# Moving the first weight cast to GpSimd and rescheduling the statistics of the final norm on the Vector engine

A Trainium2 kernel in raw Bass, reviewed for correctness before it was run.

## The reference

~~~python
import math
import jax
import jax.numpy as jnp
from jax import lax
import numpy as np
D_MODEL = 1024
BATCH = 1
SEQ = 256
DEPTH = 2
ATT_HEADS = 4
ATT_HEAD_DIM = 64
ATT_WIDTH = ATT_HEADS * ATT_HEAD_DIM
DILATED_PATTERNS = ((128, 1), (512, 4), (2048, 16))
POOL_WINDOWS = (2, 4, 8, 16)
POOL_GROUP_DIM = 64
POOL_WIDTH = len(POOL_WINDOWS) * POOL_GROUP_DIM
DN_HEADS = 4
DN_HEAD_DIM = 128
DN_WIDTH = DN_HEADS * DN_HEAD_DIM
DN_CONV = 4
DN_CHUNK = 64
MIX_WIDTH = ATT_WIDTH + POOL_WIDTH + DN_WIDTH
IN_SPLITS = (ATT_WIDTH, ATT_WIDTH, ATT_WIDTH, POOL_WIDTH,
             DN_WIDTH, DN_WIDTH, DN_WIDTH, DN_WIDTH, DN_HEADS, DN_HEADS)
IN_WIDTH = sum(IN_SPLITS)
D_FF = 2816
ROPE_THETA = 10000.0
EPS = 1e-6
kernel_name = "hybrid_dilated_pool_deltanet_macaron"
def rms_norm(x, w):
    xf = x.astype(jnp.float32)
    y = xf * lax.rsqrt(jnp.mean(xf * xf, axis=-1, keepdims=True) + EPS)
    return (y * w).astype(x.dtype)
def swiglu(h, w_gate, w_up, w_down):
    return (jax.nn.silu(h @ w_gate) * (h @ w_up)) @ w_down
def rotary_tables(positions, dim):
    inv_freq = ROPE_THETA ** (-jnp.arange(0, dim, 2, dtype=jnp.float32) / dim)
    ang = positions.astype(jnp.float32)[..., None] * inv_freq
    return jnp.cos(ang)[:, :, None, :], jnp.sin(ang)[:, :, None, :]
def apply_rope(t, cos, sin):
    t1, t2 = jnp.split(t.astype(jnp.float32), 2, axis=-1)
    return jnp.concatenate([t1 * cos - t2 * sin, t2 * cos + t1 * sin], axis=-1).astype(t.dtype)
def dilated_window_attention(q, k, v, window, dilation):
    B, S, H, E = q.shape
    n = window // dilation
    span = n * dilation
    L = -(-S // span) * span
    M = L // dilation
    nb = M // n
    def to_blocks(t):
        t = jnp.pad(t, ((0, 0), (0, L - S), (0, 0), (0, 0)))
        return t.reshape(B, nb, n, dilation, H, E)
    def with_prev(t):
        prev = jnp.pad(t, ((0, 0), (1, 0), (0, 0), (0, 0), (0, 0), (0, 0)))[:, :-1]
        return jnp.concatenate([prev, t], axis=2)
    qb = to_blocks(q)
    kk = with_prev(to_blocks(k))
    vv = with_prev(to_blocks(v))
    s = jnp.einsum('bcqrhe,bckrhe->bcrhqk', qb, kk).astype(jnp.float32) / math.sqrt(E)
    qi = jnp.arange(n)[:, None]
    ki = jnp.arange(2 * n)[None, :]
    dist = n + qi - ki
    blk = jnp.arange(nb)[:, None, None]
    valid = (dist >= 0) & (dist <= n) & ((blk - 1) * n + ki >= 0)
    s = jnp.where(valid[None, :, None, None], s, -jnp.inf)
    m = jnp.max(s, axis=-1, keepdims=True)
    p = jnp.exp(s - m)
    den = jnp.sum(p, axis=-1, keepdims=True)
    o = jnp.einsum('bcrhqk,bckrhe->bcqrhe', (p / den).astype(vv.dtype), vv)
    lse = (m + jnp.log(den))[..., 0]
    o = o.reshape(B, L, H, E)[:, :S]
    lse = lse.transpose(0, 1, 4, 2, 3).reshape(B, L, H)[:, :S]
    return o, lse
def dilated_attention(q, k, v):
    outs, lses = [], []
    for window, dilation in DILATED_PATTERNS:
        o, lse = dilated_window_attention(q, k, v, window, dilation)
        outs.append(o)
        lses.append(lse)
    wts = jax.nn.softmax(jnp.stack(lses, axis=0), axis=0)
    y = sum(wts[i][..., None] * outs[i].astype(jnp.float32) for i in range(len(outs)))
    return y.astype(q.dtype)
def multiscale_pool(u, pool_w, pool_scale):
    B, S, _ = u.shape
    G = len(POOL_WINDOWS)
    ug = u.reshape(B, S, G, POOL_GROUP_DIM)
    cs = jnp.cumsum(ug.astype(jnp.float32), axis=1)
    t = jnp.arange(S)
    pooled = []
    for g, w in enumerate(POOL_WINDOWS):
        csg = cs[:, :, g]
        lower = jnp.pad(csg, ((0, 0), (w, 0), (0, 0)))[:, :S]
        count = jnp.minimum(t + 1, w).astype(jnp.float32)[None, :, None]
        pooled.append((csg - lower) / count)
    pooled = jnp.stack(pooled, axis=2) - ug.astype(jnp.float32)
    y = jnp.einsum('bsgc,gcd->bsgd', pooled.astype(u.dtype), pool_w)
    return y.reshape(B, S, POOL_WIDTH) * pool_scale
def causal_depthwise_conv(u, w):
    K = w.shape[0]
    up = jnp.pad(u, ((0, 0), (K - 1, 0), (0, 0)))
    return lax.conv_general_dilated(up, w[:, None, :], window_strides=(1,), padding='VALID',
                                    dimension_numbers=('NWC', 'WIO', 'NWC'),
                                    feature_group_count=u.shape[-1])
def l2_normalize(t):
    tf = t.astype(jnp.float32)
    return tf * lax.rsqrt(jnp.sum(tf * tf, axis=-1, keepdims=True) + EPS)
def chunk_gated_delta_rule(q, k, v, g, beta):
    B, S, H, Dk = q.shape
    Dv = v.shape[-1]
    C = DN_CHUNK
    N = S // C
    to_c = lambda t: t.astype(jnp.float32).reshape(B, N, C, H, -1).transpose(1, 0, 3, 2, 4)
    qc, kc, vc = to_c(q), to_c(k), to_c(v)
    beta = beta.astype(jnp.float32).reshape(B, N, C, H).transpose(1, 0, 3, 2)
    g = jnp.cumsum(g.astype(jnp.float32).reshape(B, N, C, H).transpose(1, 0, 3, 2), axis=-1)
    kb = kc * beta[..., None]
    vb = vc * beta[..., None]
    lower = jnp.tril(jnp.ones((C, C), dtype=bool))
    strict = jnp.tril(jnp.ones((C, C), dtype=bool), -1)
    diff = g[..., :, None] - g[..., None, :]
    decay = jnp.where(lower, jnp.exp(jnp.where(lower, diff, 0.0)), 0.0)
    A = jnp.where(strict, jnp.einsum('nbhid,nbhjd->nbhij', kb, kc) * decay, 0.0)
    eye = jnp.eye(C, dtype=jnp.float32)
    T = lax.linalg.triangular_solve(eye + A, jnp.broadcast_to(eye, A.shape),
                                    left_side=True, lower=True)
    u = T @ vb
    w = T @ (kb * jnp.exp(g)[..., None])
    intra = jnp.where(lower, jnp.einsum('nbhid,nbhjd->nbhij', qc, kc) * decay, 0.0)
    def step(state, xs):
        q_i, k_i, u_i, w_i, g_i, a_i = xs
        v_new = u_i - w_i @ state
        o = (q_i * jnp.exp(g_i)[..., None]) @ state + a_i @ v_new
        g_last = g_i[..., -1]
        k_dec = k_i * jnp.exp(g_last[..., None] - g_i)[..., None]
        state = state * jnp.exp(g_last)[..., None, None] + jnp.einsum('bhck,bhcv->bhkv', k_dec, v_new)
        return state, o
    state0 = jnp.zeros((B, H, Dk, Dv), dtype=jnp.float32)
    _, o = lax.scan(step, state0, (qc, kc, u, w, g, intra))
    return o.transpose(1, 0, 3, 2, 4).reshape(B, S, H, Dv)
def gated_deltanet(q, k, v, z, b, a, conv_w, a_log, dt_bias, norm_w):
    B, S, _ = q.shape
    qkv = jax.nn.silu(causal_depthwise_conv(jnp.concatenate([q, k, v], axis=-1), conv_w))
    q, k, v = jnp.split(qkv, 3, axis=-1)
    q = l2_normalize(q.reshape(B, S, DN_HEADS, DN_HEAD_DIM)) * (DN_HEAD_DIM ** -0.5)
    k = l2_normalize(k.reshape(B, S, DN_HEADS, DN_HEAD_DIM))
    v = v.reshape(B, S, DN_HEADS, DN_HEAD_DIM)
    beta = jax.nn.sigmoid(b.astype(jnp.float32))
    g = -jnp.exp(a_log.astype(jnp.float32)) * jax.nn.softplus(a.astype(jnp.float32) + dt_bias)
    o = chunk_gated_delta_rule(q, k, v, g, beta)
    o = rms_norm(o, norm_w) * jax.nn.silu(z.reshape(B, S, DN_HEADS, DN_HEAD_DIM).astype(jnp.float32))
    return o.reshape(B, S, DN_WIDTH).astype(z.dtype)
def setup_inputs(seed: int = 0) -> dict:
    key = jax.random.key(seed)
    ks = jax.random.split(key, 24)
    nrm = lambda kk, shape, fan_in: jax.random.normal(kk, shape, jnp.float32) * (fan_in ** -0.5)
    gain = lambda kk, shape: 1.0 + 0.05 * jax.random.normal(kk, shape, jnp.float32)
    L = DEPTH
    x = jax.random.normal(ks[0], (BATCH, SEQ, D_MODEL), jnp.float32)
    positions = jnp.broadcast_to(jnp.arange(SEQ, dtype=jnp.int32), (BATCH, SEQ))
    dt = jnp.exp(jax.random.uniform(ks[12], (L, DN_HEADS), jnp.float32,
                                    math.log(1e-3), math.log(1e-1)))
    dt_bias = dt + jnp.log(-jnp.expm1(-dt))
    a_log = jnp.log(jax.random.uniform(ks[11], (L, DN_HEADS), jnp.float32, 1.0, 16.0))
    return {
        "x": x,
        "positions": positions,
        "ffn1_norm": gain(ks[1], (L, D_MODEL)),
        "ffn1_w_gate": nrm(ks[2], (L, D_MODEL, D_FF), D_MODEL),
        "ffn1_w_up": nrm(ks[3], (L, D_MODEL, D_FF), D_MODEL),
        "ffn1_w_down": nrm(ks[4], (L, D_FF, D_MODEL), D_FF),
        "mix_norm": gain(ks[5], (L, D_MODEL)),
        "w_in": nrm(ks[6], (L, D_MODEL, IN_WIDTH), D_MODEL),
        "pool_w": nrm(ks[7], (L, len(POOL_WINDOWS), POOL_GROUP_DIM, POOL_GROUP_DIM), POOL_GROUP_DIM),
        "pool_scale": gain(ks[8], (L, POOL_WIDTH)),
        "dn_conv_w": nrm(ks[9], (L, DN_CONV, 3 * DN_WIDTH), DN_CONV),
        "dn_a_log": a_log,
        "dn_dt_bias": dt_bias,
        "dn_out_norm": gain(ks[13], (L, DN_HEAD_DIM)),
        "w_out": nrm(ks[14], (L, MIX_WIDTH, D_MODEL), MIX_WIDTH),
        "ffn2_norm": gain(ks[15], (L, D_MODEL)),
        "ffn2_w_gate": nrm(ks[16], (L, D_MODEL, D_FF), D_MODEL),
        "ffn2_w_up": nrm(ks[17], (L, D_MODEL, D_FF), D_MODEL),
        "ffn2_w_down": nrm(ks[18], (L, D_FF, D_MODEL), D_FF),
        "final_norm": gain(ks[19], (D_MODEL,)),
    }
def reference(x, positions, ffn1_norm, ffn1_w_gate, ffn1_w_up, ffn1_w_down, mix_norm, w_in,
              pool_w, pool_scale, dn_conv_w, dn_a_log, dn_dt_bias, dn_out_norm, w_out,
              ffn2_norm, ffn2_w_gate, ffn2_w_up, ffn2_w_down, final_norm):
    B, S, _ = x.shape
    cos, sin = rotary_tables(positions, ATT_HEAD_DIM)
    split_at = np.cumsum(IN_SPLITS)[:-1].tolist()
    for l in range(DEPTH):
        h = rms_norm(x, ffn1_norm[l])
        x = x + 0.5 * swiglu(h, ffn1_w_gate[l], ffn1_w_up[l], ffn1_w_down[l])
        h = rms_norm(x, mix_norm[l])
        proj = h @ w_in[l]
        aq, ak, av, pu, dq, dk, dv, dz, db, da = jnp.split(proj, split_at, axis=-1)
        aq = apply_rope(aq.reshape(B, S, ATT_HEADS, ATT_HEAD_DIM), cos, sin)
        ak = apply_rope(ak.reshape(B, S, ATT_HEADS, ATT_HEAD_DIM), cos, sin)
        av = av.reshape(B, S, ATT_HEADS, ATT_HEAD_DIM)
        ya = dilated_attention(aq, ak, av).reshape(B, S, ATT_WIDTH)
        yb = multiscale_pool(pu, pool_w[l], pool_scale[l])
        yc = gated_deltanet(dq, dk, dv, dz, db, da, dn_conv_w[l], dn_a_log[l],
                            dn_dt_bias[l], dn_out_norm[l])
        x = x + jnp.concatenate([ya, yb, yc], axis=-1) @ w_out[l]
        h = rms_norm(x, ffn2_norm[l])
        x = x + 0.5 * swiglu(h, ffn2_w_gate[l], ffn2_w_up[l], ffn2_w_down[l])
    return rms_norm(x, final_norm)
_drawn_inputs = setup_inputs
def setup_inputs(seed=0):
    import zlib
    import numpy as np
    out = dict(_drawn_inputs(seed))
    spreads = {}
    factors = {}
    for name, (base, spread) in spreads.items():
        noise = np.random.default_rng([zlib.crc32(name.encode()), seed]).standard_normal(out[name].shape)
        drawn = base * np.exp(spread * noise) if base else spread * noise
        out[name] = jnp.asarray(drawn.astype(out[name].dtype))
    for name, factor in factors.items():
        out[name] = (out[name] * factor).astype(out[name].dtype)
    return out
~~~

## The kernel before

This version passed the check below.

Parts that the change does not touch are left out, as marked.

~~~python
import math
from contextlib import ExitStack
import numpy as np
import concourse.bass as bass
from concourse import mybir
F32 = mybir.dt.float32
F32R = mybir.dt.float32r
I32 = mybir.dt.int32
ALU = mybir.AluOpType
ACT = mybir.ActivationFunctionType
AX = mybir.AxisListType
P = 128
D_MODEL = 1024
SEQ = 256
DEPTH = 2
D_FF = 2816
EPS = 1e-6
HALVES = SEQ // P
KT = D_MODEL // P
TILES = D_FF // P
NW = 512
TURN_ORDER = ((0, 0), (1, 0), (0, 1), (1, 1))
ROW_ORDER = ((0, 0), (0, 1), (1, 0), (1, 1))
SPLIT_ORDER = (0, 2, 1, 3, 4, 6, 5, 7)
# ... lines 25 to 29 left out
ATT_HEADS, ATT_DIM = 4, 64
ATT_SCALE = ATT_DIM ** -0.5
PATTERNS = ((128, 1), (512, 4), (2048, 16))
POOL_WINDOWS = (2, 4, 8, 16)
POOL_DIM = 64
DN_HEADS = 4
DN_SCALE = 128 ** -0.5
TAPS = 4
UNITS = HALVES * DN_HEADS
ROPE_THETA = 10000.0
COL_AQ, COL_DQ, COL_DK, COL_DV, COL_DZ, IN_WIDTH = 0, 1024, 1536, 2048, 2560, 3080
GATES = 2 * DN_HEADS
SLOTS = 6
OUT_PIECES = KT
OUT_ORDER = (2, 3, 0, 1, 4, 5, 6, 7)
POS_QK, POS_V, POS_Z, POS_LATE, FIRST_OUT = 6, 14, 18, 22, 24
ATT_EARLY = 6
ATT_BANKS = (0, 1, 2, 0, 1, 2, 2, 3)
GATE_PIECES = (4, 5)
WITH_GATES = P + 4
MIX_SLOTS = [0, 1, 3, 4, 2, 5] + [1, 3, 4, 2, 5, 0] * 2 + [1, 3, 4, 2, 0, 1] + [5, 3, 4, 2, 0, 1, 5, 2]
MIX_PIECES = len(MIX_SLOTS)
assert MIX_PIECES == FIRST_OUT + OUT_PIECES
FFN_PIECES = 3 * TILES
LAYER_PIECES = 2 * FFN_PIECES + MIX_PIECES
NEWTON_ENTRIES = 12 * DEPTH
MIX_BASE = FFN_PIECES
FFN_BASE = (0, FFN_PIECES + MIX_PIECES)
STAGE_BASE = (FFN_BASE[0], MIX_BASE, FFN_BASE[1])
SLOT_USES_MIX = [MIX_SLOTS.count(s) for s in range(SLOTS)]
SLOT_USES_FFN = TILES // 2
SLOT_USES = [2 * SLOT_USES_FFN + n for n in SLOT_USES_MIX]
# ... lines 62 to 68 left out
LN_EXP, SILU = "natural_log_exp_and_others", "silu_and_others"
LEVELS = (2, 4, 8, 16)
Z_LEVELS = 2
TRIG_STEPS = 4
WARM = 4
KEEP = 5
N_LEVELS = len(LEVELS) + 2
HALF = P // 2
BLOCKS = [slice(0, HALF), slice(HALF, P)]
QUARTER = P // 4
QUARTERS = [slice(QUARTER * i, QUARTER * (i + 1)) for i in range(4)]
EVEN = HALF // 2
C_IDENT = 0
C_ONES = C_IDENT + P
C_FIRST = C_ONES + P
C_FREQ = C_FIRST
C_TRI = C_FREQ + ATT_DIM // 2
C_NEG = C_TRI + P
C_PAIR = C_NEG + P
C_LEVEL = C_PAIR + HALF
C_ATT = C_LEVEL + EVEN * len(LEVELS)
C_POOL = C_ATT + 3 * P
C_END = C_POOL + len(POOL_WINDOWS) * (SEQ + P)
R_CONV = 0
R_PSCALE = R_CONV + TAPS * 3 * DN_HEADS
R_ONORM = R_PSCALE + 2
R_END = R_ONORM + 1
# ... lines 96 to 127 left out
def build(nc, x, positions, ffn1_norm, ffn1_w_gate, ffn1_w_up, ffn1_w_down, mix_norm, w_in, pool_w,
# ... lines 129 to 131 left out
    with ctx:
        def sb(name, shape, dt=F32):
            return ctx.enter_context(nc.sbuf_tensor(name, shape, dt))
        def signal(name, per_layer=0, start=0):
            return Signal(ctx.enter_context(nc.semaphore(name)), per_layer, start)
        cst = sb("cst", [P, C_END])
        xr = sb("xr", [P, HALVES, D_MODEL])
        X = sb("X", [P, KT, 2, SEQ], F32R)
        Xh, Xl = X[:, :, 0, :], X[:, :, 1, :]
        raw = sb("raw", [P, SLOTS, D_MODEL])
        Wh = sb("Wh", [P, SLOTS, KT * WITH_GATES], F32R)
        Wl = sb("Wl", [P, SLOTS, KT * WITH_GATES], F32R)
        gate_raw = sb("gate_raw", [P, DEPTH, KT, GATES])
# ... lines 145 to 147 left out
        hid = sb("hid", [P, 2, SEQ])
        stat = sb("stat", [P, HALVES, 8])
        bias = sb("bias", [P, 1])
        prm_rows = sb("prm_rows", [R_END, DEPTH, P])
# ... lines 152 to 161 left out
        QK = sb("QK", [P, DN_HEADS, 2, SEQ])
        VT = sb("VT", [P, DN_HEADS, SEQ])
        SZ = sb("SZ", [P, DN_HEADS, SEQ])
        early = sb("early", [P, 10 * 256])
        V = early[:, 0:1024].rearrange("p (u d) -> p u d", u=UNITS)
# ... lines 167 to 170 left out
        xs = early[:, 0:KT * SEQ].rearrange("p (k t) -> p k t", k=KT)
        big = sb("big", [P, HALVES, D_MODEL])
        dec = sb("dec", [P, UNITS, P])
        grow = sb("grow", [P, UNITS, P])
# ... lines 175 to 180 left out
        PM = sb("PM", [P, UNITS, P])
# ... lines 182 to 206 left out
        R1, QS = Dm[:, 0:4, :], Dm[:, 4:8, :]
        Yf = PM
        def with_gates(t):
            a, b = (MIX_SLOTS[i] for i in GATE_PIECES)
            return t[:, a:b + 1:b - a, :].rearrange("p s (k c) -> p s k c", k=KT)
        gates_of = gate_raw[:, :, :, :].rearrange("p l k (s e) -> p l s k e", s=2)
        squares = [t[:, :, :].rearrange("p a t -> p (a t)") for t in (gact, hid)]
        bank = [ctx.enter_context(nc.psum_tensor(f"bank{i}", [P, NW], F32)) for i in range(8)]
        acc = [[bank[0], bank[1]], [bank[2], bank[3]]]
        gbank, ubank = [bank[4], bank[6]], [bank[5], bank[7]]
        xbank = ([bank[0], bank[6], bank[1], bank[2]], [bank[4], bank[5], bank[6], bank[7]],
                 [bank[0], bank[6], bank[1], bank[2]])
        rbank = (bank[0], bank[3], bank[0])
        def xt(n, k):
            return xbank[n][k // 2][:, (k % 2) * SEQ:(k % 2 + 1) * SEQ]
        ident = cst[:, C_IDENT:C_IDENT + P]
        tri = cst[:, C_TRI:C_TRI + P]
        neg = cst[:, C_NEG:C_NEG + P]
        ones = cst[:, C_ONES:C_ONES + P]
        att_mask = cst[:, C_ATT:C_ATT + 3 * P]
        ident_made = signal("ident_made")
        x_in = [signal(f"x_in{c}") for c in range(HALVES)]
        masks_in = signal("masks_in")
        rows_in = signal("rows_in")
        up_first = signal("up_first")
        small_in = signal("small_in")
        zeroed = signal("zeroed")
        prm_turned = signal("prm_turned")
        prm_copied = signal("prm_copied")
        norm_first_in = signal("norm_first_in")
        norms_in = signal("norms_in")
        norms_turned = signal("norms_turned")
        pos_in = signal("pos_in")
        trig_step = signal("trig_step")
        out_dve = signal("out_dve")
        out_act = signal("out_act")
        root_dve = signal("root_dve")
        out_written = signal("out_written")
        landed = [signal(f"landed{s}", 16 * SLOT_USES[s]) for s in range(SLOTS)]
        hi_cast = signal("hi_cast", LAYER_PIECES)
        lo_cast = signal("lo_cast", LAYER_PIECES, SLOTS)
        out_used = signal("out_used", OUT_PIECES)
        norm_w_in = signal("norm_w_in")
        x_new = signal("x_new", 12)
        ss_done = signal("ss_done", 12)
        var_done = signal("var_done", 6)
        ln_done = signal("ln_done", 6)
        rs_done = signal("rs_done", 6)
        newton = signal("newton", 12)
# ... lines 256 to 376 left out
        FFN = ((ffn1_w_gate, ffn1_w_up, ffn1_w_down), (ffn2_w_gate, ffn2_w_up, ffn2_w_down))
# ... lines 378 to 387 left out
        def _(sp):
            for c in range(HALVES):
                sp.dma_start(xr[:, c, :], x[0, c * P:(c + 1) * P, :]).then_inc(x_in[c].sem, 16)
            def load(layer, index, s, src, dst):
                sp.wait_ge(*lo_cast.at(layer, index - SLOTS + 1))
                sp.dma_start(dst, src).then_inc(landed[s].sem, 16)
            def load_tile(layer, f, t, par, first=False):
                gate, up, down = FFN[f]
# ... lines 396 to 398 left out
                load(layer, t * 3 + (base + 1), s + 1, cols(up, layer, t * P), piece(raw, s + 1))
                load(layer, t * 3 + (base + (4 if first else 2)), s + 2, down[layer, bass.ds(t * P, P), :], raw[:, s + 2, :])
            def load_ffn(layer, f):
                if f == 1:
                    gate, up, down = FFN[f]
                    for s in (3, 4, 0, 1, 5, 2):
# ... lines 405 to 407 left out
                        src = (cols(gate, layer, t * P), cols(up, layer, t * P), down[layer, t * P:(t + 1) * P, :])[j]
                        sp.dma_start(raw[:, s, :] if j == 2 else piece(raw, s), src).then_inc(landed[s].sem, 16)
                else:
                    load_tile(layer, f, 0, 0)
# ... lines 412 to 417 left out
            for layer in range(DEPTH):
                load_ffn(layer, 0)
                for i in range(MIX_PIECES):
# ... lines 421 to 423 left out
                    if i < FIRST_OUT:
                        h, j = divmod(i - POS_QK, 2)
                        first = (COL_AQ + i * P if i < ATT_EARLY else (COL_DQ, COL_DK)[j] + h * P if i < POS_V
                                 else COL_DV + (i - POS_V) * P if i < POS_Z else COL_DZ + (i - POS_Z) * P if i < POS_LATE
                                 else COL_AQ + (i - POS_LATE + ATT_EARLY) * P)
                        src, dst = cols(w_in, layer, first), piece(raw, s)
                    else:
                        k = OUT_ORDER[i - FIRST_OUT]
                        src, dst = w_out[layer, k * P:(k + 1) * P, :], raw[:, s, :]
                    sp.dma_start(dst, src).then_inc(landed[s].sem, 16)
                load_ffn(layer, 1)
            sp.dma_start(norm_w[:, :], final_norm.partition_broadcast(P)).then_inc(norm_w_in.sem, 16)
# ... lines 436 to 440 left out
        def _(pool):
            one = pool.to_reg(1.0)
            def made(op):
                op.then_inc(ident_made.sem, 1)
            made(nc.gpsimd.memset(ident, 0.0))
            made(nc.gpsimd.memset(ones, 1.0))
            pool.wait_ge(ident_made.sem, 2)
            made(nc.gpsimd.affine_select(out=ident.unsqueeze(1), in_=ident.unsqueeze(1), compare_op=ALU.not_equal, fill=one,
                                         base=0, pattern=[[0, 1], [-1, P]], channel_multiplier=1))
            def trig_tables(pause):
                n_step = [0]
                def step(op):
                    n_step[0] += 1
                    op.then_inc(trig_step.sem, 1)
                    pool.wait_ge(trig_step.sem, n_step[0])
                    pause(n_step[0])
                both, turns, tmp, square, poly = qT[:, 0, :], qT[:, 1, :], kT[:, 0, :], kT[:, 1, :], pooled[:, 1, :]
                pool.wait_ge(pos_in.sem, 16)
                pool.wait_ge(masks_in.sem, 16)
                step(nc.gpsimd.tensor_copy(pos_f[:, :], pos_i[:, :]))
                half = ATT_DIM // 2
# ... lines 462 to 494 left out
            def scale_tile(layer, T, par):
                pool.wait_ge(*gsum_done.at(layer, T + 1))
                nc.gpsimd.tensor_tensor(gact[:, par, :], gact[:, par, :], rB, ALU.mult).then_inc(gate_scaled.sem, 1)
                pool.wait_ge(*silu_done.at(layer, T + 1))
                nc.gpsimd.tensor_tensor(gact[:, par, :], gact[:, par, :], rB, ALU.mult).then_inc(silu_scaled.sem, 1)
            def load_tables():
                pool.dma_start(cst[:, C_FIRST:], consts[:, :]).then_inc(masks_in.sem, 16)
                for l in range(DEPTH):
                    pool.dma_start(gate_raw[:, l, :, :], cols(w_in, l, IN_WIDTH - GATES, GATES)).then_inc(gate_raw_in.sem, 16)
            def load_small():
                pool.dma_start(dt_all[:, :, :].rearrange("p l h -> p (l h)"),
                               dn_dt_bias.rearrange("l h -> (l h)").partition_broadcast(P)).then_inc(small_in.sem, 16)
                pool.dma_start(al_all[:, :, :].rearrange("p l h -> p (l h)"),
                               dn_a_log.rearrange("l h -> (l h)").partition_broadcast(P)).then_inc(small_in.sem, 16)
                for l in range(DEPTH):
                    for a in range(2):
                        pool.dma_start(pw[a * POOL_DIM:(a + 1) * POOL_DIM, l, :, :],
                                       pool_w[l].rearrange("(j a) c d -> a c j d", a=2)[a]).then_inc(small_in.sem, 16)
            def ffn(layer, f):
                pool.wait_ge(*rb_done.at(layer, 2 * f + 1))
                done = 0
                if layer == 0 and f == 0:
                    tile = [0]
                    def next_tile(step):
                        if step % TRIG_STEPS == 0:
                            scale_tile(layer, tile[0], tile[0] % 2)
                            tile[0] += 1
                    next_tile(0)
                    load_tables()
                    next_tile(0)
                    load_small()
                    trig_tables(next_tile)
                    if tile[0] % 2:
                        next_tile(0)
                    done = tile[0] // 2
                else:
                    scale_tile(layer, 1 + f * TILES, 1)
                    done = 1
                with pool.Fori(done, TILES // 2) as g:
                    for par in range(2):
                        scale_tile(layer, g * 2 + (par + f * TILES), par)
            pool.wait_ge(landed[1].sem, 16)
            nc.gpsimd.tensor_copy(Wh[:, 1, 0:D_MODEL], raw[:, 1, :]).then_inc(up_first.sem, 1)
            for layer in range(DEPTH):
                ffn(layer, 0)
                pool.wait_ge(*att_in.at(layer, ATT_EARLY))
                nc.gpsimd.memset(DT[:, :, 0:HALF], 0.0).then_inc(cleared.sem, 1)
                pool.wait_ge(*gstep.at(layer, 15))
                nc.gpsimd.tensor_tensor(grow[:, :, :], tri.unsqueeze(1).broadcast_to([P, UNITS, P]),
                                        ga[:, 9, 0:8].unsqueeze(2).broadcast_to([P, UNITS, P]),
                                        ALU.mult).then_inc(tri_g.sem, 1)
                for c in range(HALVES):
                    pool.wait_ge(*lt_raw.at(layer, 2 * c + 2))
                    pool.sem_inc(lt_seen.sem, 1)
                    u = LT[:, 4 * c:4 * c + 4, :]
                    nc.gpsimd.affine_select(out=u, in_=u, compare_op=ALU.not_equal, fill=one, base=0,
                                            pattern=[[0, 4], [-1, P]],
                                            channel_multiplier=1).then_inc(lt_done.sem, 1)
                pool.wait_ge(*v_turned.at(layer, 2))
                for c in range(HALVES):
                    pool.wait_ge(*att_read.at(layer, 2 + c + 1))
                    a8 = big[:, c, 0:512].rearrange("p (h e) -> p h e", e=ATT_DIM)
                    o8 = qkr[:, c, :].rearrange("p (h e) -> p h e", e=ATT_DIM)
                    t8 = rtmp[:, c, :].rearrange("p (h e) -> p h e", e=ATT_DIM)
                    cb = cosd[:, c, :].unsqueeze(1).broadcast_to([P, 8, ATT_DIM])
                    sbd = sind[:, c, :].unsqueeze(1).broadcast_to([P, 8, ATT_DIM])
                    nc.gpsimd.tensor_tensor(o8, a8, cb, ALU.mult).then_inc(rope_cos.sem, 1)
                    nc.gpsimd.tensor_tensor(t8, a8, sbd, ALU.mult).then_inc(rope_sin.sem, 1)
                    pool.wait_ge(*rope_cos.at(layer, c + 1))
                    pool.wait_ge(*rope_sin.at(layer, c + 1))
                    h = ATT_DIM // 2
                    nc.gpsimd.tensor_tensor(o8[:, :, 0:h], o8[:, :, 0:h], t8[:, :, h:],
# ... lines 567 to 571 left out
        def _(pe):
            for s, n in ((gates_done, 2), (ups_done, 2), (downs_done, 2)):
                pe.sem_inc(s.sem, n)
            def turn_norms():
                pe.wait_ge(norm_first_in.sem, 16)
# ... lines 577 to 591 left out
            def column_piece(outp, s):
                for k in range(KT):
                    m = three(outp, piece(Wh, s)[:, k, :], piece(Wl, s)[:, k, :], Xh[:, k, :], Xl[:, k, :],
                              k == 0, k == KT - 1)
                return m
            def wide_piece(b, s, layer, index):
                pe.wait_ge(*hi_cast.at(layer, index + 1))
                for k in range(KT):
                    nc.tensor.matmul(b[:, :], piece(Wh, s)[:, k, :], X[:, k, :, :], start=k == 0, stop=False)
                pe.wait_ge(*lo_cast.at(layer, index + 1))
                for k in range(KT):
# ... lines 603 to 622 left out
            def first_pair(layer, f, between):
                n, T, base = 2 * f, f * TILES, FFN_BASE[f]
                def wide(b, s, blocks, wait=False):
                    pe.wait_ge(*hi_cast.at(layer, base + s + 1))
                    for j in blocks:
                        k = SPLIT_ORDER[j]
                        if wait:
                            block_ready(layer, n, j)
                        nc.tensor.matmul(b[:, :], piece(Wh, s)[:, k, :], X[:, k, :, :], start=j == 0, stop=False,
                                         skip_group_check=True)
                def low(b, s, blocks):
# ... lines 634 to 721 left out
            def gate_up(layer, f, t, par, index=0):
                T = t + f * TILES
# ... lines 724 to 787 left out
            def mixer(layer):
# ... lines 789 to 792 left out
                def first_piece():
                    s, out = MIX_SLOTS[POS_QK], bank[0][:, 0:SEQ]
                    pe.wait_ge(*hi_cast.at(layer, MIX_BASE + POS_QK + 1))
                    for p in range(KT // 2):
                        pe.wait_ge(*xs_lo.at(layer, p + 1))
# ... lines 798 to 1116 left out
        def landed_use(layer, f, t_use, s):
            before = 0 if f == 0 else SLOT_USES_FFN + SLOT_USES_MIX[s]
            return landed[s].sem, layer * landed[s].per_layer + (t_use * 16) + 16 * (before + 1)
        def mix_free(i):
            q = mix_occupant(i)
# ... lines 1122 to 1134 left out
        def _(act):
            def hi(s):
                return nc.scalar.activation(Wh[:, s, 0:D_MODEL], raw[:, s, :], ACT.Copy).then_inc(hi_cast.sem, 1)
            def hi_mix(layer, i):
                s = MIX_SLOTS[i]
                act.wait_ge(landed[s].sem, layer * landed[s].per_layer
                            + 16 * (SLOT_USES_FFN + MIX_SLOTS[:i].count(s) + 1))
                sig, n = mix_free(i)
                act.wait_ge(*sig.at(layer, n))
                if i in GATE_PIECES:
                    nc.scalar.activation(mix_piece(Wh, i), piece(raw, s), ACT.Copy).then_inc(hi_cast.sem, 1)
                else:
                    hi(s)
            def hi_first(layer, f, s):
                act.wait_ge(*landed_use(layer, f, 0, s))
                if f == 0:
# ... lines 1151 to 1160 left out
            def inverse(layer, n, c):
                act.wait_ge(*var_done.at(layer, 2 * n + c + 1))
                nc.scalar.activation(stat[:, c, 3:4], stat[:, c, 2:3], ACT.Ln).then_inc(ln_done.sem, 1)
                act.wait_ge(*ln_done.at(layer, 2 * n + c + 1))
                nc.scalar.activation(stat[:, c, 4:5], stat[:, c, 3:4], ACT.Exp, scale=-0.5).then_inc(rs_done.sem, 1)
            def norm_final():
                for c in range(HALVES):
                    for b in range(2):
                        act.wait_ge(*x_new.at(DEPTH, 2 * c + b + 1))
                        if c == 1:
                            act.wait_ge(*ss_done.at(DEPTH, b + 1))
                        nc.scalar.activation(squares[b], xr[:, c, b * NW:(b + 1) * NW], ACT.Square, scale=D_MODEL ** -0.5,
                                             accum_out=stat[:, c, b:b + 1]).then_inc(ss_done.sem, 1)
                    act.wait_ge(newton.sem, NEWTON_ENTRIES + 3 * c + 1)
                    act.wait_ge(*ss_done.at(DEPTH, 2 * c + 2))
                    nc.scalar.activation(stat[:, c, 3:4], stat[:, c, 1:2], ACT.Ln, bias=stat[:, c, 5:6]).then_inc(ln_done.sem, 1)
                    act.wait_ge(*ln_done.at(DEPTH, c + 1))
                    nc.scalar.activation(stat[:, c, 4:5], stat[:, c, 3:4], ACT.Exp, scale=-0.5).then_inc(rs_done.sem, 1)
                act.wait_ge(root_dve.sem, 2)
                act.wait_ge(weighed.sem, 1)
                nc.scalar.activation(big[:, 1, 0:NW], big[:, 1, 0:NW], ACT.Copy, scale=stat[:, 1, 7:8]).then_inc(out_act.sem, 1)
                act.wait_ge(out_act.sem, 1)
                act.dma_start(out[0, P:SEQ, 0:NW], big[:, 1, 0:NW]).then_inc(out_written.sem, 16)
            def enter(layer, n, fourth_cast=None):
                first = layer == 0 and n == 0
                def square(c, b):
                    x_ready(layer, n, c, b)
                    nc.scalar.activation(big[:, c, b * NW:(b + 1) * NW], xr[:, c, b * NW:(b + 1) * NW], ACT.Square,
                                         scale=D_MODEL ** -0.5, accum_out=stat[:, c, b:b + 1]).then_inc(ss_done.sem, 1)
                def split(j):
                    k = SPLIT_ORDER[j]
                    if j % 4 >= 2:
                        act.wait_ge(*xl_done.at(layer, 8 * n + j - 1))
                    nc.scalar.activation((X0h if n == 1 else Xh)[:, k, :], xt(n, k), ACT.Copy,
                                         scale=nrm_all[:, n, layer, k:k + 1]).then_inc(xh_done.sem, 1)
                if first:
                    for c, b in ROW_ORDER[0:2]:
                        square(c, b)
                    act.wait_ge(zeroed.sem, 2)
                    act.wait_ge(*turned.at(layer, 3))
                    for j in range(4):
                        split(j)
                    hi_first(layer, 0, 0)
                else:
                    for c, b in TURN_ORDER[0:2]:
                        square(c, b)
                    act.wait_ge(*turned.at(layer, 4 * n + 2))
                    for j in range(4):
                        split(j)
                    if fourth_cast is not None:
                        fourth_cast()
                    else:
                        square(*TURN_ORDER[2])
                act.wait_ge(*turned.at(layer, 4 * n + 4))
                for j in range(4, 8):
                    split(j)
                if first:
                    act.wait_ge(up_first.sem, 1)
                    act.wait_ge(*hi_cast.at(layer, 1))
                    act.sem_inc(hi_cast.sem, 1)
                    for c, b in ROW_ORDER[2:4]:
                        square(c, b)
                else:
                    if fourth_cast is not None:
                        square(*TURN_ORDER[2])
                    square(1, 1)
                for c in range(HALVES):
                    inverse(layer, n, c)
                act.preload_act_table_set(SILU)
                if first:
                    hi_first(layer, 0, 3)
            def gate_low(layer, f, t, par):
                T = t + f * TILES
                act.wait_ge(*gates_done.at(layer, T + 1))
                act.wait_ge(*gsum_done.at(layer, T - 1))
                nc.scalar.activation(low[:, 0, par, :], gbank[par][:, SEQ:], ACT.Copy).then_inc(glow_done.sem, 1)
            def silu(layer, f, t, par):
                T = t + f * TILES
                act.wait_ge(*gate_scaled.at(layer, T + 1))
                nc.scalar.activation(gact[:, par, :], gact[:, par, :], ACT.Silu).then_inc(silu_done.sem, 1)
            def up_low(layer, f, t, par):
                T = t + f * TILES
                act.wait_ge(*ups_done.at(layer, T + 1))
                act.wait_ge(*mul_done.at(layer, T - 1))
                nc.scalar.activation(low[:, 1, par, :], ubank[par][:, SEQ:], ACT.Copy).then_inc(ulow_done.sem, 1)
            def hidden_high(layer, f, t, par):
                T = t + f * TILES
                act.wait_ge(*mul_done.at(layer, T + 1))
                act.wait_ge(*downs_done.at(layer, T - 1))
                nc.scalar.activation(aH[:, par, :], hid[:, par, :], ACT.Copy).then_inc(ah_done.sem, 1)
            def first_step(layer, f):
                gate_low(layer, f, 0, 0)
                up_low(layer, f, 0, 0)
                if layer == 0 and f == 0:
                    hi_first(layer, f, 4)
                hi_first(layer, f, 2)
                silu(layer, f, 0, 0)
                hidden_high(layer, f, 0, 0)
                hi_first(layer, f, 5)
            def step(layer, f, t, par, next_use):
                T = t + f * TILES
# ... lines 1262 to 1294 left out
            def mixer(layer):
# ... lines 1296 to 1319 left out
                def copy_half(j):
# ... lines 1321 to 1326 left out
                    if j < ATT_EARLY:
                        act.wait_ge(*rcol_done.at(layer, c + 1))
                        act.wait_ge(*ss_done.at(layer, 8))
                        if width > P:
                            nc.scalar.activation(ga[:, 0, c * GATES:(c + 1) * GATES].rearrange("p (s e) -> p s e", s=2),
                                                 src[:, :, P:], ACT.Copy, scale=stat[:, c, 7:8]).then_inc(gates_in.sem, 1)
                        op = nc.scalar.activation(to, src[:, :, 0:P], ACT.Copy, scale=stat[:, c, 7:8])
                    else:
                        op = nc.scalar.activation(to, src[:, :, 0:P], ACT.Copy)
# ... lines 1336 to 1344 left out
                if layer == 0:
                    act.wait_ge(gate_raw_in.sem, 16 * DEPTH)
                nc.scalar.activation(with_gates(Wh)[:, :, :, P:], gates_of[:, layer, :, :, :], ACT.Copy).then_inc(gate_hi.sem, 1)
                copy_half(2)
                hi_mix(layer, 6)
# ... lines 1350 to 1535 left out
        def _(dve):
# ... lines 1537 to 1539 left out
            def lo_piece(layer, index, s):
                dve.wait_ge(*hi_cast.at(layer, index + 1))
                lo(s)
            def lo_mix(layer, i):
                if i in GATE_PIECES:
                    dve.wait_ge(*hi_cast.at(layer, MIX_BASE + i + 1))
                    nc.vector.tensor_tensor(mix_piece(Wl, i), piece(raw, MIX_SLOTS[i]), mix_piece(Wh, i).bitcast(F32),
                                            ALU.subtract).then_inc(lo_cast.sem, 1)
                else:
                    lo_piece(layer, MIX_BASE + i, MIX_SLOTS[i])
            def lo_gates(layer):
                dve.wait_ge(*gate_hi.at(layer, 1))
                nc.vector.tensor_tensor(with_gates(Wl)[:, :, :, P:], gates_of[:, layer, :, :, :],
                                        with_gates(Wh)[:, :, :, P:].bitcast(F32), ALU.subtract).then_inc(gate_lo.sem, 1)
            def variance(layer, n, c):
                st = [stat[:, c, i:i + 1] for i in range(8)]
                dve.wait_ge(*ss_done.at(layer, 4 * n + quarter_no(layer, n, c, 1)))
                nc.vector.tensor_scalar(st[2], st[0], st[1], EPS, ALU.add, ALU.add).then_inc(var_done.sem, 1)
            def refine(layer, n, c):
                st = [stat[:, c, i:i + 1] for i in range(8)]
                dve.wait_ge(*rs_done.at(layer, 2 * n + c + 1))
                nc.vector.scalar_tensor_tensor(st[5], st[2], st[4], st[4], ALU.mult, ALU.mult).then_inc(newton.sem, 1)
                dve.wait_ge(*newton.at(layer, 2 * (2 * n + c) + 1))
                nc.vector.tensor_scalar(st[6], st[5], -0.5, 1.5, ALU.mult, ALU.add).then_inc(newton.sem, 1)
                dve.wait_ge(*newton.at(layer, 2 * (2 * n + c) + 2))
                return st[6], st[4]
            def enter(layer, n, update_quarter=None):
# ... lines 1567 to 1572 left out
                def root(c):
                    a, b = refine(layer, n, c)
                    if n == 1:
                        nc.vector.tensor_tensor(stat[:, c, 7:8], a, b, ALU.mult).then_inc(rcol_done.sem, 1)
                    nc.vector.tensor_scalar(diag[:, c, :], ident, a, b, ALU.mult, ALU.mult).then_inc(diag_done.sem, 1)
                if update_quarter is None:
# ... lines 1579 to 1618 left out
            def gate_sum(layer, f, t, par):
                T = t + f * TILES
# ... lines 1621 to 1624 left out
            def up_sum(layer, f, t, par):
                T = t + f * TILES
# ... lines 1627 to 1631 left out
            def hidden(layer, f, t, par):
                T = t + f * TILES
# ... lines 1634 to 1637 left out
            def hidden_low(layer, f, t, par):
                T = t + f * TILES
# ... lines 1640 to 1671 left out
            def step(layer, f, t, par):
                s = 3 * (1 - par)
                def cast(j):
                    dve.wait_ge(*hi_cast.at(layer, t * 3 + (FFN_BASE[f] + 3 + j + 1)))
                    lo(s + j)
                gate_sum(layer, f, t, par)
# ... lines 1678 to 1683 left out
            def last_step(layer, f, follow):
                T = (f + 1) * TILES
# ... lines 1686 to 1996 left out
            for s, n in ((lo_cast, SLOTS), (silu_done, 2), (mul_done, 2), (ah_done, 2), (al_done, 2), (gsum_done, 2)):
                dve.sem_inc(s.sem, n)
            dve.sem_inc(x_new.sem, 4)
            nc.vector.memset(bias[:, 0:1], EPS).then_inc(zeroed.sem, 1)
            dve.wait_ge(zeroed.sem, 1)
            dve.wait_ge(ident_made.sem, 3)
            def mixer_casts(layer):
                return lambda j: lo_mix(layer, j)
            def next_casts(layer):
                def cast(j):
                    if layer < DEPTH - 1:
                        lo_piece(layer + 1, j, j)
                return cast
            for layer in range(DEPTH):
                enter(layer, 0, None if layer == 0 else update(layer - 1, 2, 0.5, downs_done.at(layer - 1, 2 * TILES)))
                ffn(layer, 0, mixer_casts(layer))
                enter(layer, 1, update(layer, 0, 0.5, downs_done.at(layer, TILES)))
                mixer(layer)
                enter(layer, 2, update(layer, 1, 1.0, out_used.at(layer, OUT_PIECES)))
                ffn(layer, 1, next_casts(layer))
            last = update(DEPTH - 1, 2, 0.5, downs_done.at(DEPTH - 1, 2 * TILES))
            def half_variance(c):
                dve.wait_ge(*ss_done.at(DEPTH, 2 * c + 1))
                nc.vector.tensor_scalar(stat[:, c, 5:6], stat[:, c, 0:1], EPS, None, ALU.add).then_inc(newton.sem, 1)
            def final_root(c):
                st = [stat[:, c, i:i + 1] for i in range(8)]
                dve.wait_ge(*ss_done.at(DEPTH, 2 * c + 2))
                nc.vector.tensor_scalar(st[2], st[0], st[1], EPS, ALU.add, ALU.add).then_inc(var_done.sem, 1)
                dve.wait_ge(*var_done.at(DEPTH, c + 1))
                dve.wait_ge(*rs_done.at(DEPTH, c + 1))
                nc.vector.scalar_tensor_tensor(st[5], st[2], st[4], st[4], ALU.mult, ALU.mult).then_inc(newton.sem, 1)
                dve.wait_ge(newton.sem, NEWTON_ENTRIES + 3 * c + 2)
                nc.vector.tensor_scalar(st[6], st[5], -0.5, 1.5, ALU.mult, ALU.add).then_inc(newton.sem, 1)
                dve.wait_ge(newton.sem, NEWTON_ENTRIES + 3 * c + 3)
                nc.vector.tensor_tensor(st[7], st[6], st[4], ALU.mult).then_inc(root_dve.sem, 1)
                dve.wait_ge(root_dve.sem, c + 1)
            def finish(c, b):
                q = slice(b * NW, (b + 1) * NW)
                if c == 1:
                    dve.wait_ge(*x_new.at(DEPTH, 4))
                nc.vector.scalar_tensor_tensor(big[:, c, q], xr[:, c, q], stat[:, c, 7:8], norm_w[:, q], ALU.mult,
                                               ALU.mult).then_inc(out_dve.sem, 1)
            last(0, 0)
            last(0, 1)
            half_variance(0)
            last(1, 0)
            dve.wait_ge(norm_w_in.sem, 16)
            dve.wait_ge(*x_new.at(DEPTH, 3))
            nc.vector.tensor_tensor(big[:, 1, 0:NW], xr[:, 1, 0:NW], norm_w[:, 0:NW], ALU.mult).then_inc(weighed.sem, 1)
            last(1, 1)
            final_root(0)
            half_variance(1)
            finish(0, 0)
            final_root(1)
            finish(1, 1)
            finish(0, 1)
_INS = ("x", "positions", "ffn1_norm", "ffn1_w_gate", "ffn1_w_up", "ffn1_w_down", "mix_norm", "w_in", "pool_w",
        "pool_scale", "dn_conv_w", "dn_a_log", "dn_dt_bias", "dn_out_norm", "w_out", "ffn2_norm", "ffn2_w_gate",
        "ffn2_w_up", "ffn2_w_down", "final_norm")
def kernel(**inputs):
    import concourse.bacc as bacc
    from concourse.bass_utils import run_bass_kernel_spmd
    nc = bacc.Bacc("TRN2", target_bir_lowering=False, num_devices=1)
    arrays = {n: np.ascontiguousarray(inputs[n]) for n in _INS}
    arrays["consts"] = constants()
    args = {n: nc.dram_tensor(f"in_{n}", a.shape, mybir.dt.from_np(a.dtype), kind="ExternalInput").ap()
            for n, a in arrays.items()}
    args["out"] = nc.dram_tensor("out_x", (1, SEQ, D_MODEL), F32, kind="ExternalOutput").ap()
    build(nc, **args)
    r = run_bass_kernel_spmd(nc, [{f"in_{n}": a for n, a in arrays.items()}], core_ids=[0])
    return r.results[0]["out_x"]
~~~

## The change

The first gate and up weight pieces are both rounded to float32r on GpSimd, which is idle at the start. It counts them directly in `hi_cast`, so the Scalar engine drops one cast and the `up_first` relay. In the final norm, the sum of the two half variances becomes its own step, `whole_variance`. The half variance of the second row block moves ahead of the first block's root, so that the Scalar engine can start the second logarithm sooner and the Vector engine waits less.

~~~diff
--- before.py
+++ after.py
@@ -227,9 +227,8 @@
         ident_made = signal("ident_made")
         x_in = [signal(f"x_in{c}") for c in range(HALVES)]
         masks_in = signal("masks_in")
         rows_in = signal("rows_in")
-        up_first = signal("up_first")
         small_in = signal("small_in")
         zeroed = signal("zeroed")
         prm_turned = signal("prm_turned")
         prm_copied = signal("prm_copied")
@@ -532,10 +531,11 @@
                     done = 1
                 with pool.Fori(done, TILES // 2) as g:
                     for par in range(2):
                         scale_tile(layer, g * 2 + (par + f * TILES), par)
-            pool.wait_ge(landed[1].sem, 16)
-            nc.gpsimd.tensor_copy(Wh[:, 1, 0:D_MODEL], raw[:, 1, :]).then_inc(up_first.sem, 1)
+            for i in range(2):
+                pool.wait_ge(landed[i].sem, 16)
+                nc.gpsimd.tensor_copy(Wh[:, i, 0:D_MODEL], raw[:, i, :]).then_inc(hi_cast.sem, 1)
             for layer in range(DEPTH):
                 ffn(layer, 0)
                 pool.wait_ge(*att_in.at(layer, ATT_EARLY))
                 nc.gpsimd.memset(DT[:, :, 0:HALF], 0.0).then_inc(cleared.sem, 1)
@@ -1199,9 +1199,8 @@
                     act.wait_ge(zeroed.sem, 2)
                     act.wait_ge(*turned.at(layer, 3))
                     for j in range(4):
                         split(j)
-                    hi_first(layer, 0, 0)
                 else:
                     for c, b in TURN_ORDER[0:2]:
                         square(c, b)
                     act.wait_ge(*turned.at(layer, 4 * n + 2))
@@ -1214,11 +1213,8 @@
                 act.wait_ge(*turned.at(layer, 4 * n + 4))
                 for j in range(4, 8):
                     split(j)
                 if first:
-                    act.wait_ge(up_first.sem, 1)
-                    act.wait_ge(*hi_cast.at(layer, 1))
-                    act.sem_inc(hi_cast.sem, 1)
                     for c, b in ROW_ORDER[2:4]:
                         square(c, b)
                 else:
                     if fourth_cast is not None:
@@ -1227,8 +1223,9 @@
                 for c in range(HALVES):
                     inverse(layer, n, c)
                 act.preload_act_table_set(SILU)
                 if first:
+                    act.wait_ge(*hi_cast.at(layer, 2))
                     hi_first(layer, 0, 3)
             def gate_low(layer, f, t, par):
                 T = t + f * TILES
                 act.wait_ge(*gates_done.at(layer, T + 1))
@@ -2017,12 +2014,14 @@
             last = update(DEPTH - 1, 2, 0.5, downs_done.at(DEPTH - 1, 2 * TILES))
             def half_variance(c):
                 dve.wait_ge(*ss_done.at(DEPTH, 2 * c + 1))
                 nc.vector.tensor_scalar(stat[:, c, 5:6], stat[:, c, 0:1], EPS, None, ALU.add).then_inc(newton.sem, 1)
+            def whole_variance(c):
+                dve.wait_ge(*ss_done.at(DEPTH, 2 * c + 2))
+                nc.vector.tensor_scalar(stat[:, c, 2:3], stat[:, c, 0:1], stat[:, c, 1:2], EPS, ALU.add,
+                                        ALU.add).then_inc(var_done.sem, 1)
             def final_root(c):
                 st = [stat[:, c, i:i + 1] for i in range(8)]
-                dve.wait_ge(*ss_done.at(DEPTH, 2 * c + 2))
-                nc.vector.tensor_scalar(st[2], st[0], st[1], EPS, ALU.add, ALU.add).then_inc(var_done.sem, 1)
                 dve.wait_ge(*var_done.at(DEPTH, c + 1))
                 dve.wait_ge(*rs_done.at(DEPTH, c + 1))
                 nc.vector.scalar_tensor_tensor(st[5], st[2], st[4], st[4], ALU.mult, ALU.mult).then_inc(newton.sem, 1)
                 dve.wait_ge(newton.sem, NEWTON_ENTRIES + 3 * c + 2)
@@ -2039,15 +2038,17 @@
             last(0, 0)
             last(0, 1)
             half_variance(0)
             last(1, 0)
+            whole_variance(0)
             dve.wait_ge(norm_w_in.sem, 16)
             dve.wait_ge(*x_new.at(DEPTH, 3))
             nc.vector.tensor_tensor(big[:, 1, 0:NW], xr[:, 1, 0:NW], norm_w[:, 0:NW], ALU.mult).then_inc(weighed.sem, 1)
             last(1, 1)
+            half_variance(1)
             final_root(0)
-            half_variance(1)
             finish(0, 0)
+            whole_variance(1)
             final_root(1)
             finish(1, 1)
             finish(0, 1)
 _INS = ("x", "positions", "ffn1_norm", "ffn1_w_gate", "ffn1_w_up", "ffn1_w_down", "mix_norm", "w_in", "pool_w",
~~~

## The check

The check is the build for the chip, then a run in the instruction-level simulator with its race detector on. The run must end, and the outputs must be finite and agree with the reference within bounds. The ways it can end:

A. it passes
B. a data race: two accesses to the same memory (SBUF, PSUM or DRAM) that nothing orders, a PSUM bank conflict among them
C. a semaphore race: a wait that different increments can meet, or an increment or clear that is not ordered with a wait and can change what the wait sees
D. deadlock or hang: instructions wait on each other for ever, whether the build finds the cycle, the simulator stops, or the run times out
E. NaN or inf turns up in an output or on the way
F. wrong values: finite, but they differ from the reference by more than the check allows
G. a read of memory that was never written or still holds another tile's data, or an access out of bounds
H. the build refuses the kernel: no space, an operand or instruction that the hardware rules do not allow, or a check of the builder such as low-precision accumulation
I. the chip stops the program with an error

## The review, before the run

**First casts, `hi_cast`.** GpSimd waits `landed[i].sem` at 16 for slots 0 and 1, copies `raw` to `Wh`, and increments `hi_cast` to 1 and then 2. Both increments come from one engine. Each GpSimd core works in order, so the second copy cannot complete before the first.

The Scalar engine's first own increment is `hi_first(layer, 0, 3)`. It now follows `act.wait_ge(*hi_cast.at(layer, 2))`, so the third increment cannot overtake the first two. The visible `first_pair` code waits on `base + s + 1`, which is 1 and 2 for these slots, and `lo_piece` waits on `index + 1`. Both are met by the right copy.

**Reuse of `raw` and `Wh`.** The second load of slot 0 is index 6. It waits for the first `lo_cast` past the initial 6, which follows `hi_cast` 1 and therefore GpSimd's read. By the visible code, later writes of `Wh` come after the PE has used the slot, and the PE waited for `hi_cast`. The copy to float32r on GpSimd was already used for slot 1, so operands and rounding are not new.

**Deadlock at the start.** GpSimd needs only the identity steps and two loads, and the loads have `lo_cast` credit of 6 from the Vector engine. Nothing there waits on the Scalar engine, so there is no cycle.

**Final norm, `var_done` and `ss_done`.** `whole_variance(0)` and `whole_variance(1)` give counts 1 and 2 past the layers, as `final_root` expects. Their `ss_done` waits are 2 and 4. `half_variance(1)` waits for 3, which needs only `last(1, 0)` and the Scalar engine's first block. All are reachable.

**Final norm, `newton`.** This place deserves the least trust. The base is `NEWTON_ENTRIES` = 24, and three kinds of instruction increment the semaphore. The old order was:
- `half_variance(0)` 25
- `scalar_tensor_tensor` of root 0: 26
- `tensor_scalar` of root 0: 27
- `half_variance(1)` 28
- root 1: 29 and 30

The waits `NEWTON_ENTRIES + 3 * c + 2` and `+ 3` are 26 and 27 for c = 0, and match that order exactly.

The new order puts `half_variance(1)` before `final_root(0)`:
- `half_variance(0)` 25
- `half_variance(1)` 26
- `scalar_tensor_tensor` of root 0: 27
- `tensor_scalar` of root 0: 28
- root 1: 29 and 30

The waits were not renumbered. After the `scalar_tensor_tensor` that writes `st[5]`, the wait for 26 is already met by `half_variance(1)`. The following `tensor_scalar(st[6], st[5], -0.5, 1.5, ...)` can read `stat[:, 0, 5:6]` while that write is in flight.

The next wait, for 27, is met by the `scalar_tensor_tensor`. So `tensor_tensor(st[7], st[6], st[4], ...)` reads `st[6]` without waiting for its writer either. No other semaphore lies between these instructions: `var_done` and `rs_done` are waited on before the first one, and `root_dve` after the last.

Program order on the Vector engine does not close this. The Trainium skill's VectorE page ("VectorE: DVE Perf Modes") says the pipeline drain does not make a read after write on the same engine safe, and reports stale `[P,1]` statistics in exactly such pairs. The kernel fences other dependent pairs for that reason, for example `dve.wait_ge(root_dve.sem, c + 1)`.

The Scalar engine's wait for block 1 is 24 + 4 = 28. It is now met by root 0's `tensor_scalar`, which is later than needed but still after `half_variance(1)`, so its bias read is ordered and it cannot hang. Root 1's waits at 29 and 30 still match.

**Kind of failure.** The `newton` increments all come from the Vector engine in order, so which increment meets each wait is fixed. The semaphore itself is not ambiguous; it simply stands for the wrong instruction. That leaves two unordered accesses to `stat` in SBUF, which a race detector reports whatever the values turn out to be.

Chances: A 0.07, B 0.82, C 0.05, D 0.01, E 0.01, F 0.02, G 0.01, H 0.005, I 0.005.

Forecast: B

## The result

The version failed with a data race.

~~~text
RaceCondition: Single-core race (core 0)
READ(stat) without proper synchronization with prior op WRITE(stat) which is DVE instruction #1195, but this READ is only synchronized with DVE instructions through #1194.
Prior Instruction I-8376 : DVE TensorScalarPtr wait:S[rs_done]>=13 out=[dt.float32@stat_set+5:[[16, 128], [1, 1]]] in=[dt.float32@stat_set+2:[[16, 128], [1, 1]], dt.float32@stat_set+4:[[16, 128], [1, 1]], dt.float32@stat_set+4:[[16, 128], [1, 1]]] op0=AluOpType.mult reverse0=False op1=AluOpType.mult reverse1=False apply_transpose=False is_tensor_scalar_addr=False is_scalar_tensor_tensor=True is_tensor_tensor_scan=False negate_second_output=False  update:S[newton]++1
Current Instruction I-8378 : DVE TensorScalarPtr wait:S[newton]>=26 out=[dt.float32@stat_set+6:[[16, 128], [1, 1]]] in=[dt.float32@stat_set+5:[[16, 128], [1, 1]], -0.5, 1.5] op0=AluOpType.mult reverse0=False op1=AluOpType.add reverse1=False apply_transpose=False is_tensor_scalar_addr=False is_scalar_tensor_tensor=False is_tensor_tensor_scan=False negate_second_output=False  update:S[newton]++1
~~~

## The repair

A later version passed the same check. Against the failing version:

~~~diff
--- before.py
+++ after.py
@@ -1165,19 +1165,19 @@
                 nc.scalar.activation(stat[:, c, 4:5], stat[:, c, 3:4], ACT.Exp, scale=-0.5).then_inc(rs_done.sem, 1)
             def norm_final():
                 for c in range(HALVES):
                     for b in range(2):
                         act.wait_ge(*x_new.at(DEPTH, 2 * c + b + 1))
                         if c == 1:
                             act.wait_ge(*ss_done.at(DEPTH, b + 1))
                         nc.scalar.activation(squares[b], xr[:, c, b * NW:(b + 1) * NW], ACT.Square, scale=D_MODEL ** -0.5,
                                              accum_out=stat[:, c, b:b + 1]).then_inc(ss_done.sem, 1)
-                    act.wait_ge(newton.sem, NEWTON_ENTRIES + 3 * c + 1)
+                    act.wait_ge(newton.sem, NEWTON_ENTRIES + c + 1)
                     act.wait_ge(*ss_done.at(DEPTH, 2 * c + 2))
                     nc.scalar.activation(stat[:, c, 3:4], stat[:, c, 1:2], ACT.Ln, bias=stat[:, c, 5:6]).then_inc(ln_done.sem, 1)
                     act.wait_ge(*ln_done.at(DEPTH, c + 1))
                     nc.scalar.activation(stat[:, c, 4:5], stat[:, c, 3:4], ACT.Exp, scale=-0.5).then_inc(rs_done.sem, 1)
                 act.wait_ge(root_dve.sem, 2)
                 act.wait_ge(weighed.sem, 1)
                 nc.scalar.activation(big[:, 1, 0:NW], big[:, 1, 0:NW], ACT.Copy, scale=stat[:, 1, 7:8]).then_inc(out_act.sem, 1)
                 act.wait_ge(out_act.sem, 1)
                 act.dma_start(out[0, P:SEQ, 0:NW], big[:, 1, 0:NW]).then_inc(out_written.sem, 16)
@@ -2018,21 +2018,21 @@
             def whole_variance(c):
                 dve.wait_ge(*ss_done.at(DEPTH, 2 * c + 2))
                 nc.vector.tensor_scalar(stat[:, c, 2:3], stat[:, c, 0:1], stat[:, c, 1:2], EPS, ALU.add,
                                         ALU.add).then_inc(var_done.sem, 1)
             def final_root(c):
                 st = [stat[:, c, i:i + 1] for i in range(8)]
                 dve.wait_ge(*var_done.at(DEPTH, c + 1))
                 dve.wait_ge(*rs_done.at(DEPTH, c + 1))
                 nc.vector.scalar_tensor_tensor(st[5], st[2], st[4], st[4], ALU.mult, ALU.mult).then_inc(newton.sem, 1)
-                dve.wait_ge(newton.sem, NEWTON_ENTRIES + 3 * c + 2)
+                dve.wait_ge(newton.sem, NEWTON_ENTRIES + 2 * c + 3)
                 nc.vector.tensor_scalar(st[6], st[5], -0.5, 1.5, ALU.mult, ALU.add).then_inc(newton.sem, 1)
-                dve.wait_ge(newton.sem, NEWTON_ENTRIES + 3 * c + 3)
+                dve.wait_ge(newton.sem, NEWTON_ENTRIES + 2 * c + 4)
                 nc.vector.tensor_tensor(st[7], st[6], st[4], ALU.mult).then_inc(root_dve.sem, 1)
                 dve.wait_ge(root_dve.sem, c + 1)
             def finish(c, b):
                 q = slice(b * NW, (b + 1) * NW)
                 if c == 1:
                     dve.wait_ge(*x_new.at(DEPTH, 4))
                 nc.vector.scalar_tensor_tensor(big[:, c, q], xr[:, c, q], stat[:, c, 7:8], norm_w[:, q], ALU.mult,
                                                ALU.mult).then_inc(out_dve.sem, 1)
             last(0, 0)
~~~

## Which parts matter

Each of these was run through the same check:

- only the part of the repair at lines 1174 to 1174 (from `act.wait_ge(newton.sem, NEWTON_ENTRIES + 3 * c + 1)`) of the failing version: failed with a data race, as before
- only the part of the repair at lines 2027 to 2029 (from `dve.wait_ge(newton.sem, NEWTON_ENTRIES + 3 * c + 2)`) of the failing version: passed the check

## Why

The fault is in the final norm. The change moved `half_variance(1)` ahead of `final_root(0)`, but left the `newton` counts in `final_root` as they were.

In the final norm, `newton` is shared by three kinds of instruction: the sum in `half_variance`, and the `scalar_tensor_tensor` and `tensor_scalar` of `final_root`. Its base is `NEWTON_ENTRIES = 12 * DEPTH`, which is 24. The counts after each instruction are:

| Instruction | old order | new order |
|---|---|---|
| `half_variance(0)` | 25 | 25 |
| `half_variance(1)` | 28 | 26 |
| root 0, `scalar_tensor_tensor` | 26 | 27 |
| root 0, `tensor_scalar` | 27 | 28 |
| root 1, `scalar_tensor_tensor` | 29 | 29 |
| root 1, `tensor_scalar` | 30 | 30 |

`dve.wait_ge(newton.sem, NEWTON_ENTRIES + 3 * c + 2)` asks for 26 when c is 0. In the new order `half_variance(1)` supplies 26. The wait therefore no longer covers the `scalar_tensor_tensor` that writes `st[5]`, and the `tensor_scalar` after it reads `st[5]` unordered.

The tool's message fits this. `S[rs_done]>=13` is two layers of 6 plus 1, and `S[newton]>=26` is 24 + 2, so both instructions belong to c = 0. The writer's output and the reader's input are both `stat_set+5`. The reader is ordered only "through #1194", one Vector instruction before the writer, #1195. In code order that predecessor is `half_variance(1)`.

The next wait, `NEWTON_ENTRIES + 3 * c + 3`, is wrong in the same way. It asks for 27, which is now the `scalar_tensor_tensor`, so the `tensor_tensor` reads `st[6]` without covering its writer. The message names only the first pair. That the second would be reported on its own is not run.

The repair's Vector lines use `NEWTON_ENTRIES + 2 * c + 3` and `NEWTON_ENTRIES + 2 * c + 4`. For c = 0 these are 27 and 28, the counts that the two writers now reach. For c = 1 they are 29 and 30, the same as before. Each wait again names the instruction whose result is read next, so this cures the order and does not merely quiet the checker. The run with these lines alone passed. It held both lines together, so either one alone is not run.

The Scalar line, `NEWTON_ENTRIES + c + 1`, has nothing to do with the race; alone, it failed as before. For c = 0 it asks for 25, as it did. For c = 1 the unrepaired line asks for 28, which comes from root 0's `tensor_scalar`, after `half_variance(1)`. The bias read is thus ordered. It cannot lock either, because up to that increment the Vector engine's final-norm steps need from the Scalar engine no more than `rs_done` 13 and the third `ss_done` of the final norm, and the Scalar engine issues both before it reaches that wait. The new value, 26, lets the second `Ln` start without waiting for root 0. That is a matter of time, and no timing is shown.

The other parts of the change stay in the passing version: the GpSimd casts that count in `hi_cast`, the dropped `up_first`, and `whole_variance`. They are not part of the fault. The evidence does not show what values the simulator would have produced had it gone on.

## On a chip

A stale read on a chip is likely. The Trainium skill's "VectorE: DVE Perf Modes" page reports that, with no semaphore between them, a Vector instruction can read stale data that the instruction just before it wrote, measured for a `[P,1]` statistic used as the next instruction's scalar operand and for the tail of a tile read by a copy, and here the wait between them can be met before the write is done. The result could be a wrong scale for the first 128 rows of the output; this exact pair, with a wait met too early, was not run on a chip.

## The review in hindsight

The review was right in both cause and letter. The deciding step was to list every `newton` increment in the old and the new order and set the waits against the list: "the wait for 26 is already met by `half_variance(1)`". That named the pair of instructions which the tool reported.

It also judged the Scalar engine's wait correctly, "later than needed but still after `half_variance(1)`". The part runs bear this out: that line alone did not help, and the Vector lines passed without it.

Its choice of B over C rested on the increments all coming from the Vector engine in order, so that which increment meets each wait is fixed. The tool agreed by reporting unordered accesses to `stat`. Its clearance of the GpSimd casts holds too, since the passing version keeps them unchanged. One phrase goes slightly too far: the skill page's stale `[P,1]` statistic was the next operation's scalar operand, while here it is a tensor input, so the pairs are alike but not "exactly such pairs". The forecast does not depend on it.

## What to carry to other kernels

When instructions that count on one shared semaphore change places, number every increment again in the new order and compare each absolute wait with the instruction it is meant to cover. A total that still matches, or a last wait that still fits, proves nothing about the waits in the middle. Two dependent instructions on the Vector engine need a wait that cannot be met before the writer is done, or an explicit drain between them; program order is not enough.
